# A change to a kernel

A Trainium2 kernel in Tile. Each change is traced through the code before it is run; then its result is given, and at the end why.

## The inputs

From the reference program:

~~~python
D_MODEL = 1024
BATCH = 1
SEQ = 1024
DEPTH = 1
MEM_LEN = 256
HEAD_DIM = 64
POOL_WINDOWS = (2, 4, 8, 16)
POOL_GROUPS = len(POOL_WINDOWS)
POOL_WIDTH = D_MODEL // 4
POOL_CH = POOL_WIDTH // POOL_GROUPS
SB_WIDTH = D_MODEL // 2
SB_HEADS = SB_WIDTH // HEAD_DIM
MEM_HEADS = 4
MEM_WIDTH = D_MODEL // 4
MEM_HEAD_DIM = MEM_WIDTH // MEM_HEADS
MIX_WIDTH = POOL_WIDTH + SB_WIDTH + MEM_WIDTH
IN_SPLITS = (POOL_WIDTH, POOL_WIDTH, SB_WIDTH, SB_WIDTH, SB_WIDTH, SB_WIDTH, MEM_WIDTH, MEM_WIDTH)
IN_WIDTH = sum(IN_SPLITS)
Q_BLOCK = 128
EPS = 1e-6
kernel_name = "hybrid_pool_stickbreak_memory_layer"
_drawn_inputs = setup_inputs
def setup_inputs(seed: int = 0) -> dict:
    key = jax.random.key(seed)
    ks = jax.random.split(key, 12)
    f32 = jnp.float32
    x = jax.random.normal(ks[0], (BATCH, SEQ, D_MODEL), f32)
    mem = jax.random.normal(ks[1], (BATCH, MEM_LEN, D_MODEL), f32)
    norm_g = 1.0 + 0.02 * jax.random.normal(ks[2], (DEPTH, D_MODEL), f32)
    w_in = jax.random.normal(ks[3], (DEPTH, D_MODEL, IN_WIDTH), f32) * D_MODEL ** -0.5
    pool_w = jax.random.normal(ks[4], (DEPTH, POOL_GROUPS, POOL_CH, POOL_CH), f32) * POOL_CH ** -0.5
    pool_scale = 1.0 + 0.1 * jax.random.normal(ks[5], (DEPTH, POOL_WIDTH), f32)
    mem_norm_g = 1.0 + 0.02 * jax.random.normal(ks[6], (DEPTH, D_MODEL), f32)
    w_mem_kv = jax.random.normal(ks[7], (DEPTH, D_MODEL, 2 * MEM_WIDTH), f32) * D_MODEL ** -0.5
    q_norm_g = 1.0 + 0.02 * jax.random.normal(ks[8], (DEPTH, MEM_HEAD_DIM), f32)
    k_norm_g = 1.0 + 0.02 * jax.random.normal(ks[9], (DEPTH, MEM_HEAD_DIM), f32)
    w_out = jax.random.normal(ks[10], (DEPTH, MIX_WIDTH, D_MODEL), f32) * MIX_WIDTH ** -0.5
    return {"x": x, "mem": mem, "norm_g": norm_g, "w_in": w_in, "pool_w": pool_w,
            "pool_scale": pool_scale, "mem_norm_g": mem_norm_g, "w_mem_kv": w_mem_kv,
            "q_norm_g": q_norm_g, "k_norm_g": k_norm_g, "w_out": w_out}
def setup_inputs(seed=0):
    import zlib
    import numpy as np
    out = dict(_drawn_inputs(seed))
    spreads = {}
    factors = {'norm_g': 5.183, 'mem_norm_g': 8.0, 'q_norm_g': 8.0, 'k_norm_g': 8.0}
    for name, (base, spread) in spreads.items():
        noise = np.random.default_rng([zlib.crc32(name.encode()), seed]).standard_normal(out[name].shape)
        drawn = base * np.exp(spread * noise) if base else spread * noise
        out[name] = __import__('jax').numpy.asarray(drawn.astype(out[name].dtype))
    for name, factor in factors.items():
        out[name] = (out[name] * factor).astype(out[name].dtype)
    return out
~~~

## The kernel

This version passes the check below.

~~~python
from contextlib import ExitStack
import concourse.bass as bass
import concourse.tile as tile
from concourse import mybir
from concourse.masks import make_identity
from concourse._compat import with_exitstack
F32 = mybir.dt.float32
F32R = mybir.dt.float32r
AF = mybir.ActivationFunctionType
ALU = mybir.AluOpType
AX = mybir.AxisListType
P = 128
S = 1024
D = 1024
KD = D // P
NT = S // P
M = 256
HD = 64
EPS = 1e-6
@with_exitstack
def layer_kernel(
    ctx: ExitStack,
    tc: tile.TileContext,
    x: bass.AP,
    mem: bass.AP,
    norm_g: bass.AP,
    w_in: bass.AP,
    pool_w: bass.AP,
    pool_scale: bass.AP,
    mem_norm_g: bass.AP,
    w_mem_kv: bass.AP,
    q_norm_g: bass.AP,
    k_norm_g: bass.AP,
    w_out: bass.AP,
    out: bass.AP,
):
    nc = tc.nc
    const = ctx.enter_context(tc.tile_pool(name="const", bufs=1))
    pool = ctx.enter_context(tc.tile_pool(name="pool", bufs=1))
    psum = ctx.enter_context(tc.tile_pool(name="psum", bufs=1, space=bass.MemoryType.PSUM))
    xv = x[0]
    outv = out[0]
    w_in_v = w_in[0].rearrange("(k p) e -> p k e", p=P)
    w_out_v = w_out[0].rearrange("(e p) d -> p e d", p=P)
    w_kv_v = w_mem_kv[0].rearrange("(k p) e -> p k e", p=P)
    def f(ap):
        return ap.bitcast(F32)
    def ps_pj(name):
        return psum.tile([P, 512], F32, tag="pj", name=name, bufs=2)
    def ps_z(name):
        return psum.tile([P, 1024], F32, tag="z", name=name, bufs=2)
    def ps_tr(name):
        return psum.tile([P, 512], F32, tag="tr", name=name, bufs=1)
    def ps_av(name):
        return psum.tile([P, 512], F32, tag="av", name=name, bufs=1)
    bufs = {"wr": 2, "wh": 2, "wl": 2, "be": 4}
    def slot(tag, name, dt=F32):
        return pool.tile([P, 1024], dt, tag=tag, name=name, bufs=bufs.get(tag, 1))
    def slot2(tag, name, dt=F32):
        return pool.tile([P, 2048], dt, tag=tag, name=name)
    ctx.enter_context(tc.manual_schedule(engines={mybir.EngineType.PE}))
    ident = const.tile([P, P], F32, name="ident")
    make_identity(nc, ident[:])
    grow = const.tile([20, P], F32, name="grow")
    nc.scalar.dma_start(grow[0:8, :], norm_g[0].rearrange("(k p) -> k p", p=P))
    nc.scalar.dma_start(grow[8:16, :], mem_norm_g[0].rearrange("(k p) -> k p", p=P))
    nc.scalar.dma_start(grow[16:18, :], pool_scale[0].rearrange("(k p) -> k p", p=P))
    for c in range(2):
        nc.scalar.dma_start(grow[18:19, c * HD : (c + 1) * HD], q_norm_g[0:1, :])
        nc.scalar.dma_start(grow[19:20, c * HD : (c + 1) * HD], k_norm_g[0:1, :])
    mhalf = const.tile([P, 16], F32, name="mhalf")
    nc.gpsimd.memset(mhalf[:], -0.5)
    diag = const.tile([P, 1024], F32, name="diag")
    nc.gpsimd.memset(diag[:], 0.0)
    nc.gpsimd.affine_select(
        out=diag[:, 895:1024],
        in_=diag[:, 895:1024],
        pattern=[[-1, P + 1]],
        compare_op=ALU.not_equal,
        fill=1.0,
        base=0,
        channel_multiplier=1,
    )
    bones = const.tile([P, 2], F32, name="bones")
    nc.gpsimd.memset(bones[:], 0.0)
    nc.gpsimd.memset(bones[0:HD, 0:1], 1.0)
    nc.gpsimd.memset(bones[HD:P, 1:2], 1.0)
    cnt = const.tile([P, 32], F32, name="cnt")
    for r in range(2):
        nc.gpsimd.iota(
            cnt[:, r * 16 : r * 16 + 16],
            pattern=[[1, 16]],
            base=1,
            channel_multiplier=0,
            allow_small_or_imprecise_dtypes=True,
        )
        for h in range(2):
            w = 2 << (2 * r + h)
            rows = slice(h * HD, (h + 1) * HD)
            nc.vector.tensor_scalar_min(cnt[rows, r * 16 : r * 16 + 16], cnt[rows, r * 16 : r * 16 + 16], float(w))
    nc.vector.reciprocal(cnt[:], cnt[:])
    gps = ps_tr("gps")
    nc.tensor.transpose(gps[:, 0:20], grow[:], ident[0:20, 0:20])
    gcol = const.tile([P, 24], F32, name="gcol")
    nc.vector.tensor_copy(gcol[:, 0:20], gps[:, 0:20])
    nc.vector.tensor_tensor(gcol[:, 20:21], gcol[:, 18:19], gcol[:, 19:20], op=ALU.mult)
    def rsqrt_cols(ss, n, inv, name):
        r = pool.tile([P, 16], F32, tag="rs", name=f"r_{name}", bufs=4)
        v = pool.tile([P, 16], F32, tag="rsv", name=f"v_{name}", bufs=2)
        t = pool.tile([P, 16], F32, tag="rst", name=f"t_{name}", bufs=2)
        nc.vector.tensor_scalar(v[:, :n], ss, inv, EPS, op0=ALU.mult, op1=ALU.add)
        nc.gpsimd.tensor_tensor(r[:, :n], v[:, :n], mhalf[:, :n], op=ALU.pow)
        nc.vector.tensor_tensor(t[:, :n], r[:, :n], r[:, :n], op=ALU.mult)
        nc.vector.tensor_tensor(t[:, :n], t[:, :n], v[:, :n], op=ALU.mult)
        nc.vector.tensor_scalar(t[:, :n], t[:, :n], -0.5, 1.5, op0=ALU.mult, op1=ALU.add)
        nc.vector.tensor_tensor(r[:, :n], r[:, :n], t[:, :n], op=ALU.mult)
        return r
    def norm_rows(t, name):
        sq = slot("be", f"sq_{name}")
        ss = pool.tile([P, 1], F32, tag="ss", name=f"ss_{name}", bufs=4)
        nc.scalar.activation(sq[:], t, AF.Square, accum_out=ss[:])
        r = rsqrt_cols(ss[:], 1, 1.0 / D, name)
        nc.vector.tensor_scalar_mul(t, t, r[:, 0:1])
    def load_raw(src, name):
        raw = slot("wr", f"wr_{name}")
        nc.sync.dma_start(raw[:], src)
        return raw
    def split_w(raw, name):
        wh = slot("wh", f"wh_{name}", dt=F32R)
        wl = slot("wl", f"wl_{name}", dt=F32R)
        nc.scalar.activation(wh[:], raw[:], AF.Copy)
        nc.gpsimd.tensor_tensor(wl[:], raw[:], f(wh[:]), op=ALU.subtract)
        return wh, wl
    def load_w(src, name):
        return split_w(load_raw(src, name), name)
    def run(steps):
        for _, fn in steps:
            fn()
    def weave(main, fill):
        total = sum(w for w, _ in main)
        whole = sum(c for c, _ in fill)
        done, gone, n = 0.0, 0.0, 0
        for w, fn in main:
            while n < len(fill) and done < whole * gone / total:
                done += fill[n][0]
                fill[n][1]()
                n += 1
            fn()
            gone += w
        run(fill[n:])
    KC = 0.645
    def unit_half(wt, name, th, evac):
        c = slice(th * 512, (th + 1) * 512)
        box = {}
        def step(k):
            if k == 0:
                box["p"] = ps_pj(f"u_{name}_{th}")
            wh, wl = wt()
            pt = box["p"]
            kc = slice(k * P, (k + 1) * P)
            nc.tensor.matmul(pt[:], wh[:, kc], hh[k][:, c], start=(k == 0), stop=False)
            nc.tensor.matmul(pt[:], wh[:, kc], hl[k][:, c], start=False, stop=False)
            nc.tensor.matmul(pt[:], wl[:, kc], hh[k][:, c], start=False, stop=(k == KD - 1))
            if k == KD - 1:
                evac(th, c, pt)
        return [(KC, lambda k=k: step(k)) for k in range(KD)]
    def lazy_w(e0, name):
        box = []
        def get():
            if not box:
                box.append(load_w(w_in_v[:, :, e0 : e0 + P], name))
            return box[0]
        return get
    def unit(e0, name, evac, late=None):
        wt = lazy_w(e0, name)
        a = unit_half(wt, name, 0, evac)
        b = unit_half(wt, name, 1, evac)
        if late is None:
            return a + b, []
        return a + b[:2] + late(0) + b[2:], late(1)
    def chain(units):
        steps, rest = [], []
        for a, late in units:
            steps += a[:2] + rest + a[2:]
            rest = late
        return steps + rest
    def q_evac(qa, qb, extra=None):
        def evac(th, c, pt):
            nc.scalar.activation(qa[0:HD, c], pt[0:HD, :], AF.Copy)
            nc.vector.tensor_tensor(qa[HD:P, c], pt[0:HD, :], f(qa[0:HD, c]), op=ALU.subtract)
            nc.scalar.activation(qb[HD:P, c], pt[HD:P, :], AF.Copy)
            nc.vector.tensor_tensor(qb[0:HD, c], pt[HD:P, :], f(qb[HD:P, c]), op=ALU.subtract)
            if extra is not None:
                extra(th, c, pt)
        return evac
    def k_evac(ka, kb, kl):
        def evac(th, c, pt):
            nc.scalar.activation(ka[0:HD, c], pt[0:HD, :], AF.Copy)
            nc.scalar.activation(kb[HD:P, c], pt[HD:P, :], AF.Copy)
            nc.vector.tensor_tensor(kl[0:HD, c], pt[0:HD, :], f(ka[0:HD, c]), op=ALU.subtract)
            nc.vector.tensor_tensor(kl[HD:P, c], pt[HD:P, :], f(kb[HD:P, c]), op=ALU.subtract)
            nc.sync.dma_start(f(ka[HD:P, c]), f(ka[0:HD, c]))
            nc.sync.dma_start(f(kb[0:HD, c]), f(kb[HD:P, c]))
        return evac
    def v_unit(e0, name, v):
        box = {}
        def evac(th, c, pt):
            vt = pool.tile([P, 512], F32, tag="vt", name=f"vt_{name}_{th}", bufs=1)
            nc.scalar.activation(vt[:], pt[:], AF.Copy)
            box[th] = vt
        def late(th):
            def fn():
                vt = box[th]
                tp = ps_tr(f"tv_{name}_{th}")
                for i in range(4):
                    nc.tensor.transpose(tp[:, i * P : (i + 1) * P], vt[:, i * P : (i + 1) * P], ident[:])
                b = slice(4 * th, 4 * th + 4)
                tpv = tp[:].rearrange("p (b h c) -> p b h c", b=4, h=2)
                nc.scalar.activation(v[:, b, :, 0:HD], tpv, AF.Copy)
                nc.vector.tensor_tensor(v[:, b, :, HD:P], tpv, f(v[:, b, :, 0:HD]), op=ALU.subtract)
            return [(0.43, fn)]
        return unit(e0, name, evac, late)
    def gate_unit(e0, name, g, y=None):
        def evac(th, c, pt):
            nc.scalar.activation(g[:, c], pt[:], AF.Sigmoid)
            nc.vector.tensor_tensor(g[:, c], pt[:], g[:, c], op=ALU.mult)
            if y is not None:
                nc.vector.tensor_tensor(y[:, c], y[:, c], g[:, c], op=ALU.mult)
        return unit(e0, name, evac)
    hh = [slot(f"hh{k}", f"hh{k}", dt=F32R) for k in range(KD)]
    hl = [slot(f"hl{k}", f"hl{k}", dt=F32R) for k in range(KD)]
    xtags = ["G0", "G1", "G2", "G3", "qa1", "qb1", "ka1", "kb1"]
    xt = [slot(xtags[i], f"x{i}") for i in range(NT)]
    mt = [slot(f"Y{i}", f"m{i}") for i in range(2)]
    for i in range(4):
        nc.sync.dma_start(xt[i][:], xv[i * P : (i + 1) * P, :])
    raw_mq = [load_raw(w_in_v[:, :, 2560 + pr * P : 2560 + (pr + 1) * P], f"mq{pr}") for pr in range(2)]
    for i in range(4, 8):
        nc.sync.dma_start(xt[i][:], xv[i * P : (i + 1) * P, :])
    for i in range(2):
        nc.sync.dma_start(mt[i][:], mem[0][i * P : (i + 1) * P, :])
    def h_norm(th):
        for i in range(4 * th, 4 * th + 4):
            norm_rows(xt[i][:], f"x{i}")
    def h_step(th, k):
        tp = ps_z(f"tx{th}_{k}")
        for i in range(4):
            nc.tensor.transpose(tp[:, i * P : (i + 1) * P], xt[4 * th + i][:, k * P : (k + 1) * P], ident[:])
        c = slice(th * 512, (th + 1) * 512)
        nc.scalar.activation(hh[k][:, c], tp[:, 0:512], AF.Identity, scale=gcol[:, k : k + 1])
        nc.vector.scalar_tensor_tensor(
            hl[k][:, c], tp[:, 0:512], gcol[:, k : k + 1], f(hh[k][:, c]), op0=ALU.mult, op1=ALU.subtract
        )
    mh = slot2("V0", "mh", dt=F32R)[:].rearrange("p (k m) -> p k m", k=KD)
    ml = slot2("V1", "ml", dt=F32R)[:].rearrange("p (k m) -> p k m", k=KD)
    def m_step(kk):
        tp = ps_z(f"tm{kk}")
        for j in range(2):
            for i in range(2):
                k = 2 * kk + j
                nc.tensor.transpose(tp[:, j * M + i * P : j * M + (i + 1) * P], mt[i][:, k * P : (k + 1) * P], ident[:])
        for j in range(2):
            k = 2 * kk + j
            nc.scalar.activation(mh[:, k, :], tp[:, j * M : (j + 1) * M], AF.Identity, scale=gcol[:, 8 + k : 9 + k])
            nc.vector.scalar_tensor_tensor(
                ml[:, k, :], tp[:, j * M : (j + 1) * M], gcol[:, 8 + k : 9 + k], f(mh[:, k, :]), op0=ALU.mult, op1=ALU.subtract
            )
    km, vm = [], []
    def kv_all():
        kvp = [ps_pj(f"kv{i}") for i in range(2)]
        for kk in range(KD // 2):
            wh, wl = load_w(w_kv_v[:, 2 * kk : 2 * kk + 2, :], f"kv{kk}")
            for j in range(2):
                k = 2 * kk + j
                wc = slice(j * 512, (j + 1) * 512)
                for i in range(2):
                    mc = slice(i * P, (i + 1) * P)
                    nc.tensor.matmul(kvp[i][:], mh[:, k, mc], wh[:, wc], start=(k == 0), stop=False)
                    nc.tensor.matmul(kvp[i][:], ml[:, k, mc], wh[:, wc], start=False, stop=False)
                    nc.tensor.matmul(kvp[i][:], mh[:, k, mc], wl[:, wc], start=False, stop=(k == KD - 1))
        vm.append(slot("kl1", "vm", dt=F32R)[:].rearrange("p (b h c) -> p b h c", b=2, h=4))
        kmn = [slot("be", f"kmn{i}")[:, 0:256].rearrange("p (h c) -> p h c", h=4) for i in range(2)]
        for i in range(2):
            kps = kvp[i][:, 0:256].rearrange("p (h c) -> p h c", h=4)
            vps = kvp[i][:, 256:512].rearrange("p (h c) -> p h c", h=4)
            sq = slot("be", f"sqk{i}")
            nc.scalar.activation(sq[:, 0:256], kvp[i][:, 0:256], AF.Square)
            ss = pool.tile([P, 4], F32, tag="ss4", name=f"ssk{i}", bufs=2)
            nc.vector.tensor_reduce(ss[:], sq[:, 0:256].rearrange("p (h c) -> p h c", h=4), axis=AX.X, op=ALU.add)
            r = rsqrt_cols(ss[:], 4, 1.0 / HD, f"k{i}")
            nc.vector.tensor_tensor(kmn[i], kps, r[:, 0:4, None].to_broadcast([P, 4, HD]), op=ALU.mult)
            nc.scalar.activation(vm[0][:, i, :, 0:HD], vps, AF.Copy)
            nc.vector.tensor_tensor(vm[0][:, i, :, HD:P], vps, f(vm[0][:, i, :, 0:HD]), op=ALU.subtract)
        return kmn
    def km_step(kmn, pr):
        kt = slot(("qa1", "qb1")[pr], f"km{pr}", dt=F32R)[:].rearrange("p (n m) -> p n m", n=4)
        tp = ps_z(f"tk{pr}")
        for i in range(2):
            nc.tensor.transpose(
                tp[:, i * P : (i + 1) * P], kmn[i][:, 2 * pr : 2 * pr + 2, :].rearrange("p h c -> p (h c)"), ident[:]
            )
        for h in range(2):
            rows = slice(h * HD, (h + 1) * HD)
            for o in range(2):
                orow = slice(o * HD, (o + 1) * HD)
                nc.scalar.activation(kt[orow, h, :], tp[rows, 0:M], AF.Identity, scale=gcol[rows, 20:21])
            nc.vector.scalar_tensor_tensor(
                kt[rows, 2, :], tp[rows, 0:M], gcol[rows, 20:21], f(kt[rows, h, :]), op0=ALU.mult, op1=ALU.subtract
            )
        km.append(kt)
    def a_t(blocks, name):
        w = sum(P * len(b) for b in blocks)
        tp = ps_tr(f"ta_{name}")
        o = 0
        for b in blocks:
            for src in b:
                nc.tensor.transpose(tp[:, o : o + P], src, ident[:])
                o += P
        ah = pool.tile([P, 512], F32R, tag="ah", name=f"ah_{name}", bufs=2)
        al = pool.tile([P, 512], F32R, tag="al", name=f"al_{name}", bufs=2)
        nc.scalar.activation(ah[:, :w], tp[:, :w], AF.Copy)
        nc.vector.tensor_tensor(al[:, :w], tp[:, :w], f(ah[:, :w]), op=ALU.subtract)
        return ah, al, [P * len(b) for b in blocks]
    def a_v(av, vs, at, first, last):
        ah, al, ws = at
        for part in (ah, al):
            o = 0
            for n, bw in enumerate(ws):
                nc.tensor.matmul(
                    av[:, 256 - bw : 256],
                    vs[n],
                    part[:, o : o + bw],
                    start=(first and part is ah and n == 0),
                    stop=(last and part is al and n == len(ws) - 1),
                )
                o += bw
    def av_out(av, h, name, ydst=None):
        rows = slice(h * HD, (h + 1) * HD)
        other = slice((1 - h) * HD, (2 - h) * HD)
        tmp = pool.tile([P, 256], F32, tag="avt", name=f"avt_{name}", bufs=2)
        nc.scalar.activation(tmp[rows, :], av[other, :], AF.Copy)
        ydst = tmp[rows, :] if ydst is None else ydst
        nc.vector.tensor_tensor(ydst, av[rows, :], tmp[rows, :], op=ALU.add)
        return ydst
    ssb = [pool.tile([P, 16], F32, tag="ssb", name=f"ssb{pr}", bufs=2) for pr in range(2)]
    sqq = {}
    qsc = []
    def mem_q(pr):
        qa = slot(f"G{2 * pr}", f"mqa{pr}", dt=F32R)
        qb = slot(f"G{2 * pr + 1}", f"mqb{pr}", dt=F32R)
        def extra(th, c, pt):
            sqq[pr, th] = slot("be", f"sqq{pr}_{th}")
            nc.scalar.activation(sqq[pr, th][:, 0:512], pt[:], AF.Square)
        return qa, qb, q_evac(qa, qb, extra)
    def mem_ss(pr, th):
        sq = sqq[pr, th]
        sp = ps_av(f"sp{pr}_{th}")
        for i in range(4):
            nc.tensor.matmul(sp[:, 2 * i : 2 * i + 2], sq[:, i * P : (i + 1) * P], bones[:], start=True, stop=True)
        nc.vector.tensor_copy(ssb[pr][:, 8 * th : 8 * th + 8], sp[:, 0:8])
    def mem_scale(pr):
        r = rsqrt_cols(ssb[pr][:], 16, 1.0 / HD, f"q{pr}")
        sc = pool.tile([P, 16], F32, tag="qsc", name=f"qsc{pr}", bufs=2)
        nc.vector.tensor_scalar_mul(sc[:], r[:], HD**-0.5)
        qsc.append(sc)
    def mem_main(mq, ys):
        items = [(pr, h, j) for pr in range(2) for h in range(2) for j in range(NT // 2)]
        box = {}
        def qk(it):
            pr, h, j = it
            q, sc = mq[pr][h], qsc[pr]
            rows = slice(h * HD, (h + 1) * HD)
            name = f"m{pr}_{h}_{j}"
            zp = ps_z(f"z_{name}")
            for i in range(2):
                tcol = slice((2 * j + i) * P, (2 * j + i + 1) * P)
                mc = slice(i * M, (i + 1) * M)
                nc.tensor.matmul(zp[:, mc], q[:, tcol], km[pr][:, h, :], start=True, stop=False)
                nc.tensor.matmul(zp[:, mc], q[rows, tcol], km[pr][rows, 2, :], start=False, stop=True)
            nb = pool.tile([P, 8], F32, tag="nb", name=f"nb_{name}", bufs=3)
            nc.vector.tensor_reduce(
                nb[:, 0:2], zp[:, 0:512].rearrange("p (i m) -> p i m", i=2), axis=AX.X, op=ALU.max
            )
            pt = slot("be", f"pe_{name}")
            for i in range(2):
                col = 2 * (2 * j + i) + h
                mc = slice(i * M, (i + 1) * M)
                nc.vector.tensor_scalar(
                    nb[:, 2 + i : 3 + i], nb[:, i : i + 1], sc[:, col : col + 1], -1.0, op0=ALU.mult, op1=ALU.mult
                )
                nc.scalar.activation(
                    pt[:, mc],
                    zp[:, mc],
                    AF.Exp,
                    bias=nb[:, 2 + i : 3 + i],
                    scale=sc[:, col : col + 1],
                    accum_out=nb[:, 4 + i : 5 + i],
                )
            nc.vector.reciprocal(nb[:, 6:8], nb[:, 4:6])
            for i in range(2):
                mc = slice(i * M, (i + 1) * M)
                nc.vector.tensor_scalar_mul(pt[:, mc], pt[:, mc], nb[:, 6 + i : 7 + i])
            box[it] = pt
        def tr(it):
            pr, h, j = it
            pt = box[it]
            blocks = [[pt[:, i * M + b * P : i * M + (b + 1) * P] for i in range(2)] for b in range(2)]
            box[it] = a_t(blocks, f"m{pr}_{h}_{j}")
        def av(it):
            pr, h, j = it
            name = f"m{pr}_{h}_{j}"
            if j % 2 == 0:
                box["av"] = ps_av(f"av_{name}")
            acc = box["av"][:, (j % 2) * 256 : (j % 2) * 256 + 256]
            a_v(acc, [vm[0][:, b, 2 * pr + h, :] for b in range(2)], box.pop(it), True, True)
            av_out(acc, h, name, ys[pr][h * HD : (h + 1) * HD, 2 * j * P : (2 * j + 2) * P])
        steps = []
        n = len(items)
        for s in range(n + 3):
            if s < n:
                steps.append((1.0, lambda it=items[s]: qk(it)))
            if 0 <= s - 2 < n:
                steps.append((1.0, lambda it=items[s - 2]: tr(it)))
            if 0 <= s - 3 < n:
                steps.append((1.0, lambda it=items[s - 3]: av(it)))
        return steps
    def sb_main(p, q, ks, v, g):
        ka, kb, kl = ks
        groups = [(j, h) for j in range(NT // 2) for h in range(2)]
        at = {}
        def qk(j, h, i):
            kh = (ka, kb)[h]
            rows = slice(h * HD, (h + 1) * HD)
            tb = 2 * j + i
            L = (tb + 1) * P
            name = f"{p}_{h}_{tb}"
            tcol = slice(tb * P, (tb + 1) * P)
            zp = ps_z(f"z_{name}")
            for s0 in range(0, L, 512):
                sc = slice(s0, min(s0 + 512, L))
                nc.tensor.matmul(zp[:, sc], q[h][:, tcol], kh[:, sc], start=True, stop=False)
                nc.tensor.matmul(zp[:, sc], q[h][rows, tcol], kl[rows, sc], start=False, stop=True)
            be = slot("be", f"be_{name}")
            nc.gpsimd.memset(be[:, L - 1 : L], 0.0)
            nc.scalar.activation(be[:, 0 : L - 1], zp[:, 0 : L - 1], AF.Sigmoid, scale=HD**-0.5)
            nc.scalar.activation(zp[:, 1:L], zp[:, 1:L], AF.Sigmoid, scale=-(HD**-0.5))
            dstop = 1024 - L - 1
            dsl = slice(1022, dstop if dstop >= 0 else None, -1)
            nc.vector.tensor_tensor_scan(
                zp[:, L - 1 : 0 : -1], zp[:, L - 1 : 0 : -1], diag[:, dsl], 0.0, op0=ALU.mult, op1=ALU.add
            )
            nc.vector.tensor_tensor(be[:, 0 : L - 1], be[:, 0 : L - 1], zp[:, 1:L], op=ALU.mult)
            at[j, h, i] = be
        def tr(j, h, b):
            s0, s1 = 2 * b * P, (2 * b + 1) * P
            t2 = [at[j, h, 0], at[j, h, 1]]
            one = [a[:, s0 : s0 + P] for a in t2]
            two = [a[:, s1 : s1 + P] for a in (t2 if b < j else t2[1:])]
            at[j, h, "t", b] = a_t([one, two], f"{p}_{h}_{j}_{b}")
        def av(j, h, b):
            if b == 0 and h == 0:
                at["av"] = ps_av(f"av_{p}_{h}_{j}")
            acc = at["av"][:, h * 256 : h * 256 + 256]
            a_v(acc, [v[:, 2 * b, h, :], v[:, 2 * b + 1, h, :]], at.pop((j, h, "t", b)), b == 0, b == j)
            if b == j:
                rows = slice(h * HD, (h + 1) * HD)
                tcols = slice(2 * j * P, (2 * j + 2) * P)
                y = av_out(acc, h, f"{p}_{h}_{j}")
                nc.vector.tensor_tensor(g[rows, tcols], g[rows, tcols], y, op=ALU.mult)
        def qk_step(j, h, i):
            return (0.3 + 2.5e-3 * (2 * j + i + 1) * P, lambda: qk(j, h, i))
        steps = [qk_step(0, 0, 0), qk_step(0, 0, 1)]
        pend = None
        for n, (j, h) in enumerate(groups):
            nxt = [qk_step(*groups[n + 1], i) for i in range(2)] if n + 1 < len(groups) else []
            for b in range(j + 1):
                if nxt:
                    steps.append(nxt.pop(0))
                steps.append((0.8, lambda j=j, h=h, b=b: tr(j, h, b)))
                if pend is not None:
                    steps.append((0.2, pend))
                pend = lambda j=j, h=h, b=b: av(j, h, b)
            steps += nxt
        steps.append((0.2, pend))
        return steps
    def pool_parts(r, g):
        u2 = slot2("V0", f"us{r}")
        u, s = u2[:, 0:1024], u2[:, 1024:2048]
        bw = pool.tile([P, P], F32, tag="pw", name=f"pw{r}")
        bwr = pool.tile([P, 2, P], F32R, tag="pwr", name=f"pwr{r}")
        def evac(th, c, pt):
            nc.scalar.activation(u[:, c], pt[:], AF.Copy)
            if th == 1:
                mix()
        def mix():
            nc.gpsimd.memset(bw[:], 0.0)
            for h in range(2):
                rows = slice(h * HD, (h + 1) * HD)
                nc.sync.dma_start(bw[rows, rows], pool_w[0, 2 * r + h])
            nc.scalar.activation(bwr[:, 0, :], bw[:], AF.Copy)
            nc.gpsimd.tensor_tensor(bwr[:, 1, :], bw[:], f(bwr[:, 0, :]), op=ALU.subtract)
            s2 = slot("qa0", f"ps2{r}")
            cur, n, step = u, 0, 1
            wmax = 2 << (2 * r + 1)
            while step < wmax:
                nxt = (s, s2)[n % 2]
                lo = HD if 2 * step == wmax else 0
                nc.vector.tensor_copy(nxt[:, 0:step], cur[:, 0:step])
                nc.vector.tensor_tensor(nxt[lo:P, step:], cur[lo:P, step:], cur[lo:P, : S - step], op=ALU.add)
                if lo:
                    nc.vector.tensor_copy(nxt[0:lo, step:], cur[0:lo, step:])
                cur = nxt
                step *= 2
                n += 1
            cn = cnt[:, r * 16 : r * 16 + 16]
            pd = (s, s2)[n % 2]
            nc.vector.tensor_tensor(pd[:, 0:16], cur[:, 0:16], cn, op=ALU.mult)
            nc.vector.tensor_tensor(pd[:, 0:16], pd[:, 0:16], u[:, 0:16], op=ALU.subtract)
            nc.vector.scalar_tensor_tensor(pd[:, 16:], cur[:, 16:], cn[:, 15:16], u[:, 16:], op0=ALU.mult, op1=ALU.subtract)
            ph = slot("qb0", f"ph{r}", dt=F32R)
            pl = slot("ka0", f"pl{r}", dt=F32R)
            nc.scalar.activation(ph[:], pd[:, 0:1024], AF.Copy)
            nc.gpsimd.tensor_tensor(pl[:], pd[:, 0:1024], f(ph[:]), op=ALU.subtract)
            box.extend([ph, pl])
        box = []
        def out_step(th):
            ph, pl = box
            c = slice(th * 512, (th + 1) * 512)
            pt = ps_pj(f"py{r}_{th}")
            nc.tensor.matmul(pt[:], bwr[:, 0, :], ph[:, c], start=True, stop=False)
            nc.tensor.matmul(pt[:], bwr[:, 0, :], pl[:, c], start=False, stop=False)
            nc.tensor.matmul(pt[:], bwr[:, 1, :], ph[:, c], start=False, stop=True)
            nc.vector.scalar_tensor_tensor(
                g[:, c], pt[:], gcol[:, 16 + r : 17 + r], g[:, c], op0=ALU.mult, op1=ALU.mult
            )
        return unit(r * P, f"pv{r}", evac), [(KC, lambda th=th: out_step(th)) for th in range(2)]
    h_norm(0)
    w_mq = [split_w(raw_mq[pr], f"mq{pr}") for pr in range(2)]
    for k in range(KD):
        h_step(0, k)
    h_norm(1)
    for i in range(2):
        norm_rows(mt[i][:], f"m{i}")
    mq = [mem_q(pr) for pr in range(2)]
    half = {
        (pr, th): unit_half(lambda pr=pr: w_mq[pr], f"mq{pr}", th, mq[pr][2]) for pr in range(2) for th in range(2)
    }
    first = half[0, 0] + half[1, 0]
    tsteps = [lambda k=k: h_step(1, k) for k in range(KD)]
    for n, (_, fn) in enumerate(first):
        fn()
        if n >= 8:
            tsteps[n - 8]()
    msteps = [lambda kk=kk: m_step(kk) for kk in range(KD // 2)]
    ss_at = {2: (0, 0), 4: (1, 0), 11: (0, 1)}
    for n, (_, fn) in enumerate(half[0, 1] + half[1, 1]):
        fn()
        if n in ss_at:
            mem_ss(*ss_at[n])
        if n >= 4 and n % 3 == 1 and msteps:
            msteps.pop(0)()
    for fn in msteps:
        fn()
    kmn = kv_all()
    mem_ss(1, 1)
    for pr in range(2):
        mem_scale(pr)
    y_mem = [slot(f"Y{pr}", f"y_mem{pr}") for pr in range(2)]
    gs = []
    def sb_units(p):
        b = p % 2
        q = [slot(f"q{c}{b}", f"q{c}_{p}", dt=F32R) for c in "ab"]
        ks = [slot(f"k{c}{b}", f"k{c}_{p}", dt=F32R) for c in "abl"]
        v = slot2(f"V{b}", f"V_{p}", dt=F32R)[:].rearrange("p (t h c) -> p t h c", t=NT, h=2)
        g = slot(f"G{p}", f"g{p}")
        gs.append(g)
        units = [
            unit(512 + p * P, f"q{p}", q_evac(*q)),
            unit(1024 + p * P, f"k{p}", k_evac(*ks)),
            v_unit(1536 + p * P, f"v{p}", v),
            gate_unit(2048 + p * P, f"g{p}", g),
        ]
        return (q, ks, v, g), units
    cur, units = sb_units(0)
    fill = chain(units[:3])
    run(fill[:4])
    km_step(kmn, 0)
    km_step(kmn, 1)
    run(fill[4:6])
    weave(mem_main(mq, y_mem), fill[6:])
    run(chain(units[3:]))
    for p in range(4):
        main = sb_main(p, *cur)
        if p < 3:
            cur, units = sb_units(p + 1)
            weave(main, chain(units))
        else:
            gp = [slot(t, f"gp{r}") for r, t in enumerate(("kb0", "kl0"))]
            gm = [slot("be", f"gm{pr}") for pr in range(2)]
            pv, po = zip(*[pool_parts(r, gp[r]) for r in range(2)])
            gpu = [gate_unit(256 + r * P, f"pg{r}", gp[r]) for r in range(2)]
            gmu = [gate_unit(2816 + pr * P, f"mg{pr}", gm[pr], y_mem[pr]) for pr in range(2)]
            fill = chain([pv[0], gpu[0]]) + po[0] + chain([pv[1], gpu[1], gmu[0]])
            weave(main, fill + po[1] + chain([gmu[1]]))
    mixed = gp + gs + y_mem
    order = [2, 3, 4, 0, 1, 5, 6, 7]
    wtags = [("V0",), ("qa0", "qb0"), ("V1",), ("qa1", "qb1"), ("ka1", "kb1"), ("kl1", "ka0"), None, None]
    wo = []
    for n in range(8):
        dh, n2 = divmod(n, 4)
        tags = wtags[n]
        if tags is None:
            wh, wl = slot("wh", f"woh{n}", dt=F32R)[:], slot("wl", f"wol{n}", dt=F32R)[:]
        elif len(tags) == 1:
            w2 = slot2(tags[0], f"wo{n}", dt=F32R)
            wh, wl = w2[:, 0:1024], w2[:, 1024:2048]
        else:
            wh, wl = slot(tags[0], f"woh{n}", dt=F32R)[:], slot(tags[1], f"wol{n}", dt=F32R)[:]
        raw = slot("wr", f"wor{n}")
        for j in range(2):
            e = order[2 * n2 + j]
            nc.sync.dma_start(raw[:, j * 512 : (j + 1) * 512], w_out_v[:, e, dh * 512 : (dh + 1) * 512])
        nc.scalar.activation(wh, raw[:], AF.Copy)
        nc.gpsimd.tensor_tensor(wl, raw[:], f(wh), op=ALU.subtract)
        wo.append((wh, wl))
    xh, xl = [], []
    for n, e in enumerate(order):
        h_ = slot(f"hh{n}", f"xh{e}", dt=F32R)
        l_ = slot(f"hl{n}", f"xl{e}", dt=F32R)
        nc.scalar.activation(h_[:], mixed[e][:], AF.Copy)
        nc.vector.tensor_tensor(l_[:], mixed[e][:], f(h_[:]), op=ALU.subtract)
        xh.append(h_)
        xl.append(l_)
    def out_mm(dh, t, n, op):
        tcol = slice(t * P, (t + 1) * P)
        wh, wl = wo[4 * dh + n // 2]
        wc = slice((n % 2) * 512, (n % 2 + 1) * 512)
        nc.tensor.matmul(op[:], xh[n][:, tcol], wh[:, wc], start=(n == 0), stop=False)
        nc.tensor.matmul(op[:], xh[n][:, tcol], wl[:, wc], start=False, stop=False)
        nc.tensor.matmul(op[:], xl[n][:, tcol], wh[:, wc], start=False, stop=(n == KD - 1))
    def out_done(dh, t, op):
        tcol = slice(t * P, (t + 1) * P)
        dc = slice(dh * 512, (dh + 1) * 512)
        xr = slot("be", f"xr{dh}_{t}")[:, 0:512]
        nc.sync.dma_start(xr, xv[tcol, dc])
        nc.vector.tensor_tensor(xr, op[:], xr, op=ALU.add)
        nc.sync.dma_start(outv[tcol, dc], xr)
    for dh in range(2):
        for t0 in range(0, NT, 2):
            ops = [ps_pj(f"o{dh}_{t0 + i}") for i in range(2)]
            if dh == 0 and t0 == 0:
                for n in range(KD):
                    for i in range(2):
                        out_mm(dh, t0 + i, n, ops[i])
                for i in range(2):
                    out_done(dh, t0 + i, ops[i])
            else:
                for i in range(2):
                    for n in range(KD):
                        out_mm(dh, t0 + i, n, ops[i])
                    out_done(dh, t0 + i, ops[i])
_INS = [
    "x", "mem", "norm_g", "w_in", "pool_w", "pool_scale", "mem_norm_g", "w_mem_kv", "q_norm_g", "k_norm_g", "w_out",
]
_OUTS = [((1, 1024, 1024), "float32")]
def kernel(**inputs):
    import numpy as _np
    import concourse.bacc as _bacc
    import concourse.tile as _tile
    from concourse import mybir as _mybir
    from concourse.bass_utils import run_bass_kernel_spmd as _run
    nc = _bacc.Bacc("TRN2", target_bir_lowering=False, num_devices=1)
    arrays, args = {}, []
    for name in _INS:
        a = _np.ascontiguousarray(inputs[name])
        arrays[f"in_{name}_dram"] = a
        args.append(nc.dram_tensor(f"in_{name}_dram", a.shape, _mybir.dt.from_np(a.dtype), kind="ExternalInput").ap())
    for i, (shape, dtype) in enumerate(_OUTS):
        dt = _mybir.dt.from_np(_np.dtype(dtype))
        args.append(nc.dram_tensor(f"out_{i}_dram", shape, dt, kind="ExternalOutput").ap())
    with _tile.TileContext(nc) as tc:
        layer_kernel(tc, *args)
    r = _run(nc, [arrays], core_ids=[0])
    return r.results[0]["out_0_dram"]
~~~

## The check

Each version is built for the chip and then run in the instruction-level simulator with its race detector on. The run must end, and the outputs must be finite and agree with the reference within bounds. A version can fail by a data race, a semaphore race, a deadlock, NaN or inf, wrong values, a read of memory that it has not written, or a refusal by the build. The simulator fills memory that was never written with NaN and refuses most reads of bytes that still belong to an earlier tile. Tile gives a tile its slot at its first write; tiles of one tag take their slots in the order in which the code first writes them, while other ready work may be reordered; a deadlock over slots is found when the kernel is built.

## Change 1, to the kernel above

~~~diff
--- before.py
+++ after.py
@@ -45,14 +45,9 @@
     w_kv_v = w_mem_kv[0].rearrange("(k p) e -> p k e", p=P)
     def f(ap):
         return ap.bitcast(F32)
-    def ps_pj(name):
-        return psum.tile([P, 512], F32, tag="pj", name=name, bufs=2)
-    def ps_z(name):
-        return psum.tile([P, 1024], F32, tag="z", name=name, bufs=2)
-    def ps_tr(name):
-        return psum.tile([P, 512], F32, tag="tr", name=name, bufs=1)
-    def ps_av(name):
-        return psum.tile([P, 512], F32, tag="av", name=name, bufs=1)
+    banks = {"pj": 2, "z": 3, "tr": 2, "av": 1}
+    def ps(tag, name):
+        return psum.tile([P, 512], F32, tag=tag, name=name, bufs=banks[tag])
     bufs = {"wr": 2, "wh": 2, "wl": 2, "be": 4}
     def slot(tag, name, dt=F32):
         return pool.tile([P, 1024], dt, tag=tag, name=name, bufs=bufs.get(tag, 1))
@@ -70,11 +65,11 @@
         nc.scalar.dma_start(grow[19:20, c * HD : (c + 1) * HD], k_norm_g[0:1, :])
     mhalf = const.tile([P, 16], F32, name="mhalf")
     nc.gpsimd.memset(mhalf[:], -0.5)
-    diag = const.tile([P, 1024], F32, name="diag")
+    diag = const.tile([P, 640], F32, name="diag")
     nc.gpsimd.memset(diag[:], 0.0)
     nc.gpsimd.affine_select(
-        out=diag[:, 895:1024],
-        in_=diag[:, 895:1024],
+        out=diag[:, 511:640],
+        in_=diag[:, 511:640],
         pattern=[[-1, P + 1]],
         compare_op=ALU.not_equal,
         fill=1.0,
@@ -99,7 +94,7 @@
             rows = slice(h * HD, (h + 1) * HD)
             nc.vector.tensor_scalar_min(cnt[rows, r * 16 : r * 16 + 16], cnt[rows, r * 16 : r * 16 + 16], float(w))
     nc.vector.reciprocal(cnt[:], cnt[:])
-    gps = ps_tr("gps")
+    gps = ps("tr", "gps")
     nc.tensor.transpose(gps[:, 0:20], grow[:], ident[0:20, 0:20])
     gcol = const.tile([P, 24], F32, name="gcol")
     nc.vector.tensor_copy(gcol[:, 0:20], gps[:, 0:20])
@@ -125,9 +120,9 @@
         raw = slot("wr", f"wr_{name}")
         nc.sync.dma_start(raw[:], src)
         return raw
-    def split_w(raw, name):
-        wh = slot("wh", f"wh_{name}", dt=F32R)
-        wl = slot("wl", f"wl_{name}", dt=F32R)
+    def split_w(raw, name, tags=("wh", "wl")):
+        wh = slot(tags[0], f"wh_{name}", dt=F32R)
+        wl = slot(tags[1], f"wl_{name}", dt=F32R)
         nc.scalar.activation(wh[:], raw[:], AF.Copy)
         nc.gpsimd.tensor_tensor(wl[:], raw[:], f(wh[:]), op=ALU.subtract)
         return wh, wl
@@ -154,7 +149,7 @@
         box = {}
         def step(k):
             if k == 0:
-                box["p"] = ps_pj(f"u_{name}_{th}")
+                box["p"] = ps("pj", f"u_{name}_{th}")
             wh, wl = wt()
             pt = box["p"]
             kc = slice(k * P, (k + 1) * P)
@@ -211,7 +206,7 @@
         def late(th):
             def fn():
                 vt = box[th]
-                tp = ps_tr(f"tv_{name}_{th}")
+                tp = ps("tr", f"tv_{name}_{th}")
                 for i in range(4):
                     nc.tensor.transpose(tp[:, i * P : (i + 1) * P], vt[:, i * P : (i + 1) * P], ident[:])
                 b = slice(4 * th, 4 * th + 4)
@@ -243,7 +238,7 @@
         for i in range(4 * th, 4 * th + 4):
             norm_rows(xt[i][:], f"x{i}")
     def h_step(th, k):
-        tp = ps_z(f"tx{th}_{k}")
+        tp = ps(("z", "tr")[k % 2], f"tx{th}_{k}")
         for i in range(4):
             nc.tensor.transpose(tp[:, i * P : (i + 1) * P], xt[4 * th + i][:, k * P : (k + 1) * P], ident[:])
         c = slice(th * 512, (th + 1) * 512)
@@ -254,7 +249,7 @@
     mh = slot2("V0", "mh", dt=F32R)[:].rearrange("p (k m) -> p k m", k=KD)
     ml = slot2("V1", "ml", dt=F32R)[:].rearrange("p (k m) -> p k m", k=KD)
     def m_step(kk):
-        tp = ps_z(f"tm{kk}")
+        tp = ps("z", f"tm{kk}")
         for j in range(2):
             for i in range(2):
                 k = 2 * kk + j
@@ -267,7 +262,7 @@
             )
     km, vm = [], []
     def kv_all():
-        kvp = [ps_pj(f"kv{i}") for i in range(2)]
+        kvp = [ps("tr", f"kv{i}") for i in range(2)]
         for kk in range(KD // 2):
             wh, wl = load_w(w_kv_v[:, 2 * kk : 2 * kk + 2, :], f"kv{kk}")
             for j in range(2):
@@ -294,7 +289,7 @@
         return kmn
     def km_step(kmn, pr):
         kt = slot(("qa1", "qb1")[pr], f"km{pr}", dt=F32R)[:].rearrange("p (n m) -> p n m", n=4)
-        tp = ps_z(f"tk{pr}")
+        tp = ps("z", f"tk{pr}")
         for i in range(2):
             nc.tensor.transpose(
                 tp[:, i * P : (i + 1) * P], kmn[i][:, 2 * pr : 2 * pr + 2, :].rearrange("p h c -> p (h c)"), ident[:]
@@ -310,7 +305,7 @@
         km.append(kt)
     def a_t(blocks, name):
         w = sum(P * len(b) for b in blocks)
-        tp = ps_tr(f"ta_{name}")
+        tp = ps("tr", f"ta_{name}")
         o = 0
         for b in blocks:
             for src in b:
@@ -354,7 +349,7 @@
         return qa, qb, q_evac(qa, qb, extra)
     def mem_ss(pr, th):
         sq = sqq[pr, th]
-        sp = ps_av(f"sp{pr}_{th}")
+        sp = ps("av", f"sp{pr}_{th}")
         for i in range(4):
             nc.tensor.matmul(sp[:, 2 * i : 2 * i + 2], sq[:, i * P : (i + 1) * P], bones[:], start=True, stop=True)
         nc.vector.tensor_copy(ssb[pr][:, 8 * th : 8 * th + 8], sp[:, 0:8])
@@ -371,7 +366,7 @@
             q, sc = mq[pr][h], qsc[pr]
             rows = slice(h * HD, (h + 1) * HD)
             name = f"m{pr}_{h}_{j}"
-            zp = ps_z(f"z_{name}")
+            zp = ps("z", f"z_{name}")
             for i in range(2):
                 tcol = slice((2 * j + i) * P, (2 * j + i + 1) * P)
                 mc = slice(i * M, (i + 1) * M)
@@ -399,7 +394,7 @@
             nc.vector.reciprocal(nb[:, 6:8], nb[:, 4:6])
             for i in range(2):
                 mc = slice(i * M, (i + 1) * M)
-                nc.vector.tensor_scalar_mul(pt[:, mc], pt[:, mc], nb[:, 6 + i : 7 + i])
+                nc.gpsimd.tensor_scalar_mul(pt[:, mc], pt[:, mc], nb[:, 6 + i : 7 + i])
             box[it] = pt
         def tr(it):
             pr, h, j = it
@@ -410,7 +405,7 @@
             pr, h, j = it
             name = f"m{pr}_{h}_{j}"
             if j % 2 == 0:
-                box["av"] = ps_av(f"av_{name}")
+                box["av"] = ps("av", f"av_{name}")
             acc = box["av"][:, (j % 2) * 256 : (j % 2) * 256 + 256]
             a_v(acc, [vm[0][:, b, 2 * pr + h, :] for b in range(2)], box.pop(it), True, True)
             av_out(acc, h, name, ys[pr][h * HD : (h + 1) * HD, 2 * j * P : (2 * j + 2) * P])
@@ -428,29 +423,40 @@
         ka, kb, kl = ks
         groups = [(j, h) for j in range(NT // 2) for h in range(2)]
         at = {}
-        def qk(j, h, i):
+        def qk(j, h, i, c):
             kh = (ka, kb)[h]
             rows = slice(h * HD, (h + 1) * HD)
             tb = 2 * j + i
             L = (tb + 1) * P
-            name = f"{p}_{h}_{tb}"
+            s0, top = c * 512, L > (c + 1) * 512
+            w = min(512, L - s0)
+            name = f"{p}_{h}_{tb}_{c}"
             tcol = slice(tb * P, (tb + 1) * P)
-            zp = ps_z(f"z_{name}")
-            for s0 in range(0, L, 512):
-                sc = slice(s0, min(s0 + 512, L))
-                nc.tensor.matmul(zp[:, sc], q[h][:, tcol], kh[:, sc], start=True, stop=False)
-                nc.tensor.matmul(zp[:, sc], q[h][rows, tcol], kl[rows, sc], start=False, stop=True)
-            be = slot("be", f"be_{name}")
-            nc.gpsimd.memset(be[:, L - 1 : L], 0.0)
-            nc.scalar.activation(be[:, 0 : L - 1], zp[:, 0 : L - 1], AF.Sigmoid, scale=HD**-0.5)
-            nc.scalar.activation(zp[:, 1:L], zp[:, 1:L], AF.Sigmoid, scale=-(HD**-0.5))
-            dstop = 1024 - L - 1
-            dsl = slice(1022, dstop if dstop >= 0 else None, -1)
-            nc.vector.tensor_tensor_scan(
-                zp[:, L - 1 : 0 : -1], zp[:, L - 1 : 0 : -1], diag[:, dsl], 0.0, op0=ALU.mult, op1=ALU.add
-            )
-            nc.vector.tensor_tensor(be[:, 0 : L - 1], be[:, 0 : L - 1], zp[:, 1:L], op=ALU.mult)
-            at[j, h, i] = be
+            zp = ps("z", f"z_{name}")
+            nc.tensor.matmul(zp[:, 0:w], q[h][:, tcol], kh[:, s0 : s0 + w], start=True, stop=False)
+            nc.tensor.matmul(zp[:, 0:w], q[h][rows, tcol], kl[rows, s0 : s0 + w], start=False, stop=True)
+            if not top:
+                at[j, h, i] = slot("be", f"be_{name}")
+                nc.gpsimd.memset(at[j, h, i][:, L - 1 : L], 0.0)
+            be = at[j, h, i]
+            wb = w if top else w - 1
+            lo = 1 if c == 0 else 0
+            nc.scalar.activation(be[:, s0 : s0 + wb], zp[:, 0:wb], AF.Sigmoid, scale=HD**-0.5)
+            if top:
+                zh = at[j, h, "c", i]
+                nc.vector.tensor_tensor(be[:, 511 : L - 1], be[:, 511 : L - 1], zh[:, 0 : L - 512], op=ALU.mult)
+            nc.scalar.activation(zp[:, lo:w], zp[:, lo:w], AF.Sigmoid, scale=-(HD**-0.5))
+            rev = slice(w - 1, lo - 1 if lo else None, -1)
+            if top:
+                dg, init = diag[:, 510::-1], at[j, h, "c", i][:, 0:1]
+            else:
+                dg, init = diag[:, 638 : 638 - (w - lo) : -1], 0.0
+            nc.vector.tensor_tensor_scan(zp[:, rev], zp[:, rev], dg, init, op0=ALU.mult, op1=ALU.add)
+            at[j, h, "c", i] = zp
+            if c == 1:
+                return
+            d = slice(0, w - 1)
+            nc.vector.tensor_tensor(be[:, d], be[:, d], zp[:, lo:w], op=ALU.mult)
         def tr(j, h, b):
             s0, s1 = 2 * b * P, (2 * b + 1) * P
             t2 = [at[j, h, 0], at[j, h, 1]]
@@ -459,7 +465,7 @@
             at[j, h, "t", b] = a_t([one, two], f"{p}_{h}_{j}_{b}")
         def av(j, h, b):
             if b == 0 and h == 0:
-                at["av"] = ps_av(f"av_{p}_{h}_{j}")
+                at["av"] = ps("av", f"av_{p}_{h}_{j}")
             acc = at["av"][:, h * 256 : h * 256 + 256]
             a_v(acc, [v[:, 2 * b, h, :], v[:, 2 * b + 1, h, :]], at.pop((j, h, "t", b)), b == 0, b == j)
             if b == j:
@@ -467,12 +473,18 @@
                 tcols = slice(2 * j * P, (2 * j + 2) * P)
                 y = av_out(acc, h, f"{p}_{h}_{j}")
                 nc.vector.tensor_tensor(g[rows, tcols], g[rows, tcols], y, op=ALU.mult)
-        def qk_step(j, h, i):
-            return (0.3 + 2.5e-3 * (2 * j + i + 1) * P, lambda: qk(j, h, i))
-        steps = [qk_step(0, 0, 0), qk_step(0, 0, 1)]
+        def qk_steps(j, h):
+            out = []
+            for i in range(2):
+                L = (2 * j + i + 1) * P
+                for c in range((L - 1) // 512, -1, -1):
+                    w = min(512, L - c * 512)
+                    out.append((0.3 + 2.2e-3 * w, lambda i=i, c=c: qk(j, h, i, c)))
+            return out
+        steps = qk_steps(0, 0)
         pend = None
         for n, (j, h) in enumerate(groups):
-            nxt = [qk_step(*groups[n + 1], i) for i in range(2)] if n + 1 < len(groups) else []
+            nxt = qk_steps(*groups[n + 1]) if n + 1 < len(groups) else []
             for b in range(j + 1):
                 if nxt:
                     steps.append(nxt.pop(0))
@@ -526,7 +538,7 @@
         def out_step(th):
             ph, pl = box
             c = slice(th * 512, (th + 1) * 512)
-            pt = ps_pj(f"py{r}_{th}")
+            pt = ps("pj", f"py{r}_{th}")
             nc.tensor.matmul(pt[:], bwr[:, 0, :], ph[:, c], start=True, stop=False)
             nc.tensor.matmul(pt[:], bwr[:, 0, :], pl[:, c], start=False, stop=False)
             nc.tensor.matmul(pt[:], bwr[:, 1, :], ph[:, c], start=False, stop=True)
@@ -535,7 +547,7 @@
             )
         return unit(r * P, f"pv{r}", evac), [(KC, lambda th=th: out_step(th)) for th in range(2)]
     h_norm(0)
-    w_mq = [split_w(raw_mq[pr], f"mq{pr}") for pr in range(2)]
+    w_mq = [split_w(raw_mq[pr], f"mq{pr}", (("qa0", "qb0"), ("ka0", "kb0"))[pr]) for pr in range(2)]
     for k in range(KD):
         h_step(0, k)
     h_norm(1)
@@ -583,11 +595,11 @@
         return (q, ks, v, g), units
     cur, units = sb_units(0)
     fill = chain(units[:3])
-    run(fill[:4])
+    run(fill[:8])
     km_step(kmn, 0)
     km_step(kmn, 1)
-    run(fill[4:6])
-    weave(mem_main(mq, y_mem), fill[6:])
+    run(fill[8:12])
+    weave(mem_main(mq, y_mem), fill[12:])
     run(chain(units[3:]))
     for p in range(4):
         main = sb_main(p, *cur)
@@ -647,7 +659,7 @@
         nc.sync.dma_start(outv[tcol, dc], xr)
     for dh in range(2):
         for t0 in range(0, NT, 2):
-            ops = [ps_pj(f"o{dh}_{t0 + i}") for i in range(2)]
+            ops = [ps("pj", f"o{dh}_{t0 + i}") for i in range(2)]
             if dh == 0 and t0 == 0:
                 for n in range(KD):
                     for i in range(2):
~~~

### Trace

1. Hunks in order.
- PSUM helpers become `ps(tag, name)`: every tile [128, 512] fp32; pj 2, z 3, tr 2, av 1.
- `diag` shrinks to 640 columns, select window 511:640.
- `gps`, `tv`, `tm`, `tk`, `ta`, `sp`, `av`, `py`, `o`: renames; z tiles are now 512 wide.
- `split_w` takes tags; `w_mq` goes to qa0/qb0 and ka0/kb0.
- `h_step` alternates z and tr.
- `kvp` moves from pj to tr.
- The softmax scale of `pt` moves to GpSimd.
- `qk` is split into 512-column chunks c, upper chunk first, carry in `at[j, h, "c", i]`.
- `qk_steps` gives up to 4 steps a group.
- `fill` cuts move to 8 and 12.

2. Space and widths. 2+3+2+1 = 8 banks of 2 KiB, the whole PSUM partition, which fits. `h_step` touches 0:512; `m_step` reaches j*256+i*128+128 = 512; `km_step` 0:256; memory `qk` 0:512. All inside the narrower z tile. SBUF shrinks with `diag`.

3. `diag`. The pattern puts 1.0 where p − jj = 0, at column 511+p; columns 0..510 stay 0 and 639 too. Non-top scan: element n writes zp column w−1−n and reads diag column 638−n. The 1 arrives at n = 127−p, chunk column w−128+p, global L−128+p, the query's own position, as before (1022−n = 895+p). Stop index 638−(w−lo): 511 for w=128, lo=1; 126 for w=512, lo=0. It is never negative and the count is w−lo. Top: `diag[:, 510::-1]` is 511 zeros, `rev = slice(511, 0, -1)` is 511 elements. Counts agree.

4. Arithmetic for L=640 (j=2, i=0). c=1: s0=512, w=128, top false, wb=127, lo=0. `be[:, 639:640]` is zeroed, `be[:, 512:639]` gets the sigmoid, the scan covers zp 127..0 and the function returns. c=0: top since 640 > 512, wb=512, `be[:, 0:512]` written. `be[:, 511:639] *= zh[:, 0:128]` pairs s with suffix s+1 (511 with global 512), 128 wide each. The scan over 511..1 starts from `zh[:, 0:1]`, the suffix at 512. Then `be[:, 0:511] *= zp[:, 1:512]`. Every column 0..638 is multiplied exactly once. L=1024: `be[:, 511:1023]` with `zh[:, 0:512]`, 512 each. L=512: c=0 only, top false, the old path. `at[j, h, "c", i]` is read as `init` before it is overwritten with the new `zp`. The values match the old scheme.

5. Operand legality. The top scan reads `zp` (PSUM), `dg` (SBUF) and a [P,1] PSUM initial value. The Trainium skill, PSUM — Partial Sum Buffer, allows VectorE one PSUM tensor input and excludes pointer scalars from the count. `be *= zh` has one PSUM input. The GpSimd `tensor_scalar_mul` reads `pt` (be) and `nb`, both SBUF, and `nb[:, 6:8]` is written by the `reciprocal` just before; Tile orders that pair. Whether the builder takes a PSUM initial value is not shown in the printed lines.

6. Step order in `sb_main`. For group (1,1), `nxt` holds 4 steps of (2,0); two pop in b=0,1 and `steps += nxt` appends the other two before the tr steps of (2,0). For j=2, three pop and one is appended; for j=3, four pop. So every `be` is complete before its `tr`.

7. z slots. `zh` lives until the c=0 scan. Sequence: A=(i0,c1), B=(i0,c0), C=(i1,c1), D=(i1,c0). D needs A released. A's last reader is B's scan on VectorE, which needs A's own scan besides B's matmuls and ScalarE work, all of it behind matmuls earlier on PE. At most two z tiles are held per pair, against three slots. For p < 3 the be allocations stay two per group, in a four-step group at the first and third step, so at most four are live and the third-step tile is the fourth, not a fifth. No cycle there.

8. tr slots with `kvp`. The tr tiles before `kv_all` are `gps` and odd `h_step` tiles, all released by their own evacuations. `kvp[0]`, `kvp[1]` take both slots and are fully read inside `kv_all`. The next tr tile is `tv` or `ta`, after those reads in code. Closed.

9. Moved `w_mq` tags. Does the first q unit need the slot that holds its own weights? Its weights come through `lazy_w` into wh/wl. `qa_0`, `qb_0`, `ka_0`, `kb_0` are first written in evacuations after all `half` matmuls, the last readers of `w_mq`, which precede on PE. Tags qa0, qb0, ka0, kb0 hold nothing earlier (`xtags` uses qa1, qb1, ka1, kb1). `raw_mq` frees wr after the split. No cycle.

10. New cuts in `fill`. `chain(units[:3])`: q 16 steps (0–15), k 16 (16–31), then v. `fill[:8]` is the th=0 half of q with its evacuation; `fill[8:12]` is half of th=1, leaving one pj tile open, finished in the weave with 2 pj slots. `km_step` reads `kmn` (be) and writes qa1/qb1, freed after `h_step(1, ·)`. The q evacuation writes qa0/qb0, free per step 9. `weave` starts with `qk` since gone=0; its `km` exists. be holders at that point: `kmn` released by `km_step`; the `sqq`, `sqk` sequence inside `kv_all` needs a look: live are sqq[1,1] (read by `mem_ss(1,1)` after), sqk0, kmn0, sqk1, kmn1. sqk0 is released after its reduce, so kmn1 finds a slot with sqq11, kmn0, sqk1 held: four. It builds.

11. V0 slot. `V_0` is first written in v's `late` step and needs `mh` released, read only in `kv_all`. Independent of the cuts.

12. PSUM accumulation. Each sb chunk now has its own bank: `start=True` then `start=False` on 0:w over all 128 partitions. After ScalarE overwrites `zp` no matmul adds to it. In memory `qk`, group i=0 completes before i=1's start clears bits, and data stays, as the same PSUM page states. Each `kvp[i]` is a separate bank.

13. Same-bank access. In the top step VectorE reads `zh` while ScalarE works on `zp`: different tiles, different banks. ScalarE's two activations on `zp` and the scan are ordered by data dependence. The in-place ScalarE write to `zp[:, lo:w]` follows the read into `be` on the same tile, tracked by Tile. `zh[:, 0:L-512]` equals the width w that c=1 wrote, so nothing unwritten is read.

14. Two VectorE inputs: `be`, `diag` start at partition 0, so no quadrant mismatch arises.

15. Weighing. No race, slot cycle, unwritten read or index error was found. The riskiest new access is the scan's `init` read from `zh[:, 0:1]` in PSUM; it is written by the c=1 scan with lo=0 (`rev` reaches column 0) and counts as a pointer scalar. A build refusal of that operand, or a slot deadlock from the scheduler's order, remains possible but is not shown by the code. The forecast is a pass.

Verdict before the run: it passes the check (chance of passing: 70 in 100).

### Result

The version passed the check.

## Why change 1 passed

A near version read memory that it had not written, or went out of bounds:

~~~text
RuntimeError: Attempt to read data for sbuf tensor be_0_0_4_1_1726 (id: 276) accessed memory that's potentially conflicting with
  - pe_m1_1_0_1244 (line 53, id: 214)
~~~

From that version to this one:

~~~diff
--- before.py
+++ after.py
@@ -443,4 +443,7 @@
             lo = 1 if c == 0 else 0
             nc.scalar.activation(be[:, s0 : s0 + wb], zp[:, 0:wb], AF.Sigmoid, scale=HD**-0.5)
+            if top:
+                zh = at[j, h, "c", i]
+                nc.vector.tensor_tensor(be[:, 511 : L - 1], be[:, 511 : L - 1], zh[:, 0 : L - 512], op=ALU.mult)
             nc.scalar.activation(zp[:, lo:w], zp[:, lo:w], AF.Sigmoid, scale=-(HD**-0.5))
             rev = slice(w - 1, lo - 1 if lo else None, -1)
@@ -451,5 +454,7 @@
             nc.vector.tensor_tensor_scan(zp[:, rev], zp[:, rev], dg, init, op0=ALU.mult, op1=ALU.add)
             at[j, h, "c", i] = zp
-            d = slice(s0 + lo - 1, s0 + w - 1)
+            if c == 1:
+                return
+            d = slice(0, w - 1)
             nc.vector.tensor_tensor(be[:, d], be[:, d], zp[:, lo:w], op=ALU.mult)
         def tr(j, h, b):
~~~

The weakest place is column 511 of `be`, the seam between the two chunks. In the upper chunk (c=1, lo=0) the suffix at `zp[:, 0]` belongs to column 511, but the sigmoid of that chunk fills only `be[:, s0 : s0 + wb]`, from 512 up. Column 511 is first written by the c=0 step, `be[:, 0:512]`.

The near version multiplied at once with `d = slice(s0 + lo - 1, s0 + w - 1)`. For `be_0_0_4_1` (L=640, s0=512, w=128) that is 511:639, so it read column 511 before this tile had written it. Those bytes of the slot still belonged to `pe_m1_1_0`, which is written as `pt` over columns 0:512. The message fits the rule of the check: most reads of bytes that still belong to an earlier tile are refused. The message names the two tiles but not the column; the column follows from the code.

This version leaves with `if c == 1: return` and does the multiply in the `top` step, `be[:, 511 : L - 1] *= zh[:, 0 : L - 512]`, after the activation that writes `be[:, 0:512]`. The unchunked kernel was protected because one activation wrote `be[:, 0 : L - 1]` before its multiply. Neither version was run on a chip.

The trace in hindsight. Step 4 decided it: it set the write of `be[:, 0:512]` before the multiply over 511:639 and showed that c=1 returns.

Step 10 is right in "finished in the weave": q's th=1 half is steps 8 to 15; `fill[8:12]` runs four, the weave the other four. Its count is too high, which does no harm: in "sqq11, kmn0, sqk1 held: four", sqk1 is already released, since kmn1 needs the reduce that last reads it, so at most three are held with kmn1. Step 11 is false in "read only in `kv_all`": `m_step` also reads `f(mh[:, k, :])`, but that read comes before `kv_all`, so the conclusion stands. Step 14's conclusion holds, though `be` and `diag` never meet in one instruction: each is paired with a PSUM tile. Step 7's "the third-step tile is the fourth" holds for p < 3; at p=3 `gm0` takes a be slot too, and the third-step tile of group (3,1) has to wait for a release.

Step 5 rested on unprinted builder behaviour; the result settles that the build and simulator accept the PSUM `init`. The slot-deadlock doubt of step 15 is settled too. Step 15 ranked `init` as riskiest; the near run points to column 511.

To carry over. When a shifted in-place update such as `be[:, s] *= zp[:, s+1]` is cut into column chunks run from the top down, list for the seam column which step first writes it under the tile's name, and check that the update touching it comes after that write.
